# A change to a kernel

A Trainium2 kernel in raw Bass. Each change is traced through the code before it is run; then its result is given, and at the end why.

## The inputs

From the reference program:

~~~python
D_MODEL = 1024
BATCH = 1
SEQ = 256
DEPTH = 2
N_MIXERS = 2
N_SSM_LAYERS = (DEPTH + 1) // 2
N_ATT_LAYERS = DEPTH // 2
SSM_WIDTH = D_MODEL // 2
SSM_CH = 16
SSM_GROUPS = SSM_WIDTH // SSM_CH
SSM_STATE = 64
DT_MIN, DT_MAX = 1e-3, 1e-1
HEAD_DIM = 64
N_HEADS = D_MODEL // HEAD_DIM
N_KV_HEADS = N_HEADS // 4
KV_GROUP = N_HEADS // N_KV_HEADS
IDX_HEADS = max(4, D_MODEL // 128)
IDX_DIM = 64
TOPK_MAX = 256
Q_BLOCK = 128
ROPE_THETA = 10000.0
ATT_SPLITS = (N_HEADS * HEAD_DIM, N_KV_HEADS * HEAD_DIM, N_KV_HEADS * HEAD_DIM,
              IDX_HEADS * IDX_DIM, IDX_DIM, IDX_HEADS)
ATT_IN_COLS = sum(ATT_SPLITS)
D_FF = 4 * D_MODEL
NORM_EPS = 1e-6
DEPTH_2 = 1
SSD_EXPAND = 2
D_INNER = SSD_EXPAND * D_MODEL
SSD_HEAD_DIM = 64
SSD_HEADS = D_INNER // SSD_HEAD_DIM
SSD_GROUPS = 8
D_STATE = 128
SSD_CONV = 4
SSD_CHUNK = 128
SSD_CONV_DIM = D_INNER + 2 * SSD_GROUPS * D_STATE
SSD_NORM_GROUP = D_INNER // SSD_GROUPS
ATTN_WINDOWS = (128, 512, 2048)
ATTN_BLOCK = 128
def setup_inputs(seed=0):
    out = dict(first_inputs(seed))
    for name, value in second_inputs(seed + 1).items():
        if name != "x":
            out[name + "_2"] = value
    return out
def setup_inputs(seed=0):
    import zlib
    import numpy as np
    out = dict(_drawn_inputs(seed))
    spreads = {}
    factors = {'ssm_lam_re': 49.958,
     'norm1_g_2': 2.832,
     'ssd_conv_b_2': 8.0,
     'd_skip_2': 21.654,
     'ssd_norm_g_2': 4.318,
     'q_norm_g_2': 8.0,
     'k_norm_g_2': 8.0,
     'norm2_g_2': 3.214,
     'ffn_conv_b_2': 8.0}
    for name, (base, spread) in spreads.items():
        noise = np.random.default_rng([zlib.crc32(name.encode()), seed]).standard_normal(out[name].shape)
        drawn = base * np.exp(spread * noise) if base else spread * noise
        out[name] = __import__('jax').numpy.asarray(drawn.astype(out[name].dtype))
    for name, factor in factors.items():
        out[name] = (out[name] * factor).astype(out[name].dtype)
    return out
~~~

## The kernel

This version passes the check below. Parts that the changes do not touch are left out, as marked.

~~~python
import concourse.bass as bass
from concourse import mybir
from contextlib import ExitStack
import numpy as np
F32 = mybir.dt.float32
F32R = mybir.dt.float32r
BF16 = mybir.dt.bfloat16
I32 = mybir.dt.int32
ALU = mybir.AluOpType
ACT = mybir.ActivationFunctionType
AXIS = mybir.AxisListType
P = 128
SEQ = 256
TB = SEQ // P
D = 1024
KD = D // P
# ... lines 17 to 25 left out
NH, NKV, HD, IH, TOPK = 16, 4, 64, 8, 64
QW, KW, IW = NH * HD, NKV * HD, IH * HD
VOFF, QIOFF = QW + KW, QW + 2 * KW
KIOFF = QIOFF + IW
WIOFF = KIOFF + HD
ATT_COLS = WIOFF + IH
ATT_TAIL = ATT_COLS - 4 * 512
# ... lines 33 to 41 left out
DFF2 = 2816
FC = DFF2 // P
C_ID, C_SEL, C_PAR, C_IOTA, C_UU, C_GT, C_NEGT, C_CAUS, C_DIL, C_COS, C_SIN = (
    0, 128, 384, 388, 452, 708, 836, 964, 1092, 1860, 1988)
C_END = 2116
C_FIRST = C_UU
# ... lines 48 to 54 stand in the diff
N_S5, N_LATE = 3, 14
P_ATT, P_B2, P_SSD, P_WOUT2 = 37, 82, 111, 143
class Ring:
    def __init__(self):
        self.n, self.uses, self.off = 0, [0] * 4, 0
    def next(self):
# ... lines 61 to 70 left out
class Steps:
    def __init__(self, eng, sem):
        self.eng, self.sem, self.n, self.off = eng, sem, 0, 0
    def link(self, ins):
        ins.then_inc(self.sem, 1)
        self.n += 1
        self.eng.wait_ge(self.sem, self.off + self.n)
# ... lines 78 to 83 left out
def build(nc, ins, out):
    ctx = ExitStack()
    with ctx:
        def sb(name, shape, dt=F32):
            return ctx.enter_context(nc.sbuf_tensor(name, shape, dt))
        sems = {}
        def S(name):
            if name not in sems:
                sems[name] = ctx.enter_context(nc.semaphore(name))
            return sems[name]
        raw = sb("raw", [P, 2, 2, 1024])
        HI = sb("HI", [P, 4, 2048], F32R)
        LO = sb("LO", [P, 4, 2048], F32R)
        XH = sb("XH", [P, KD, SEQ], F32R)
        XL = sb("XL", [P, KD, SEQ], F32R)
        HH = sb("HH", [P, 2, 2, SEQ], F32R)
        HL = sb("HL", [P, 2, 2, SEQ], F32R)
        OH = HH[:, :, :, :].rearrange("p a b t -> p (a b) t")
        OL = HL[:, :, :, :].rearrange("p a b t -> p (a b) t")
# ... lines 103 to 113 left out
        id_bf = sb("id_bf", [P, P], BF16)
# ... lines 115 to 120 left out
        acc = ctx.enter_context(nc.psum_tensor("acc", [P, TB, D], F32))
        wk = ctx.enter_context(nc.psum_tensor("wk", [P, 4, 512], F32))
        accf = acc[:, :, :].rearrange("p a n -> p (a n)")
        def carve(at, *shape):
            n = int(np.prod(shape))
            v = arena[:, at:at + n]
            if len(shape) == 2:
                return v.rearrange("p (a b) -> p a b", a=shape[0])
            if len(shape) == 3:
                return v.rearrange("p (a b c) -> p a b c", a=shape[0], b=shape[1])
            return v
        ident = cst[:, C_ID:C_ID + P]
# ... lines 133 to 165 left out
        drow = sb("drow", [16, 32])
        dcol = sb("dcol", [32, 16])
        pair = sb("pair", [1, 64])
        pairb = sb("pairb", [P, 32])
        alog = sb("alog", [P, SH])
        dtb = sb("dtb", [P, SH])
# ... lines 172 to 178 stand in the diff
        kiT = carve(8336, SEQ)
        roped = carve(11152, TB, 2176)
        rope_i = carve(9616, 2, 576)
        rope_q, rope_k = y[:, 0, :].rearrange("p (u n) -> p u n", u=2), y[:, 1, 0:512].rearrange("p (u n) -> p u n", u=2)
        rel = carve(8592, 2, 512)
# ... lines 184 to 191 stand in the diff
        kT2 = carve(9216, 12, SEQ)
        p2 = carve(0, 3, 768)
        pT2 = [carve(2304, 768), gpost[:, 0:768]]
        sqh = y[:, :, :].rearrange("p b n -> p (b n)").rearrange("p (u m) -> p u m", u=2)
        g_ssd = carve(12288, TB, D)
# ... lines 197 to 228 left out
        small = sb("small", [P, 2, 4, 4])
        top8 = sb("top8", [P, 8])
        wi_s = sb("wi_s", [P, TB, IH])
# ... lines 232 to 237 left out
        aw_in, aw_out = kview(ins["att_w_in"][0]), kview(ins["att_w_out"][0])
# ... lines 239 to 241 left out
        def _(sp):
            ring = Ring()
            def load(a, b, shape):
                first = ring.n < 2
                s, _, piece = ring.next()
                rows_k, n = shape
                for part, src in zip("ab", (a, b)):
                    if not first:
                        sp.wait_ge(S(f"lo_{part}"), piece - 1)
                    dst = raw[:, s % 2, "ab".index(part), 0:rows_k * n]
                    sp.dma_start(dst.rearrange("p (k n) -> p k n", n=n), src).then_inc(S(f"loaded_{part}{s % 2}"), 16)
# ... lines 253 to 255 left out
            def chunk4(w, c0):
                for kk in (0, 4):
                    cs = bass.ds(c0, 512)
                    load(w[:, kk:kk + 2, cs], w[:, kk + 2:kk + 4, cs], (2, 512))
            def down(w, k0):
                load(w[:, bass.ds(k0, 1), :], w[:, bass.ds(k0 + 1, 1), :], (1, 1024))
# ... lines 262 to 275 left out
            for dst, src in late_loads(ins, rows, pair, alog, dtb, drow):
                sp.dma_start(dst, src).then_inc(S("late_in"), 16)
# ... lines 278 to 280 left out
            def mlp(layer):
                up(w1[layer], 0)
                with sp.Fori(0, (MC - 2) // 2) as i:
                    ring.enter(i, 1)
                    up(w1[layer], i * 512 + 256)
                    down(w2[layer], i * 4)
                    up(w1[layer], i * 512 + 512)
                    down(w2[layer], i * 4 + 2)
                ring.leave((MC - 2) // 2)
                up(w1[layer], (MC - 1) * 256)
                down(w2[layer], 2 * MC - 4)
                down(w2[layer], 2 * MC - 2)
# ... lines 293 to 300 stand in the diff
            for off in (Q2OFF, V2OFF, K2OFF):
                for c in range(3):
                    chunk4(w_in2, off + 512 * c)
                    if off == Q2OFF and c == 0:
                        narrow(w_in2, DTOFF, SH)
            for c in range(8):
                up(w_in2, GATEOFF + 256 * c)
            down(w_atp, 0)
# ... lines 309 to 353 left out
        def low_part(eng, tensor_tensor, ring, part, n):
# ... lines 355 to 357 left out
            eng.wait_ge(S(f"hi_{part}"), piece + 1)
            tensor_tensor(LO[:, s, cs], raw[:, s % 2, "ab".index(part), 0:m], HI[:, s, cs].bitcast(F32),
                          ALU.subtract).then_inc(S(f"lo_{part}"), 1)
        def rotate(eng, link, work, x, heads, tb, outs):
            r1, r2 = (work[:, u, 0:heads * HD].rearrange("p (a d) -> p a d", d=HD) for u in range(2))
            eng.tensor_tensor(r1, x, cosT[:, tb, :].unsqueeze(1).to_broadcast([P, heads, HD]), ALU.mult)
            eng.tensor_tensor(r2[:, :, 0:32], x[:, :, 32:64], sinT[:, tb, 0:32].unsqueeze(1).to_broadcast([P, heads, 32]),
                              ALU.mult)
            link(eng.tensor_tensor(r2[:, :, 32:64], x[:, :, 0:32],
                                   sinT[:, tb, 32:64].unsqueeze(1).to_broadcast([P, heads, 32]), ALU.mult))
# ... lines 368 to 375 stand in the diff
        @block.gpsimd
        def _(pool):
            ring = Ring()
            steps = Steps(pool, S("pool_step"))
            G = nc.gpsimd
            nc.gpsimd.memset(ones[:, :], 1.0)
            steps.link(G.memset(half[:, :], -0.5))
            def row_rstd(e):
                for tb in range(TB):
# ... lines 385 to 387 left out
                    G.tensor_tensor(rstd[:, cs], nv[:, cs], half[:, cs], ALU.pow).then_inc(S("rstd_ready"), 1)
            def upto(n):
                while ring.n <= n:
                    low_part(pool, nc.gpsimd.tensor_tensor, ring, "b", size(ring.n))
# ... lines 392 to 398 left out
            G.memset(cq5[:, :, :, :], 0.0).then_inc(S("zero5_ready"), 1)
# ... lines 400 to 406 left out
            for k in range(3):
                G.memset(m5[32 * k:32 * k + 32, :, 0:32 * (3 - k)], 0.0).then_inc(S("m5_zero"), 1)
# ... lines 409 to 412 left out
            upto(6)
            row_rstd(1)
            row_rstd(2)
            upto(8)
            upto(5)
            loop(7, 1, 9)
# ... lines 419 to 432 stand in the diff
            upto(P_ATT + 16)
            loop(7, 1, P_ATT + 17)
            upto(P_B2 + 1)
            row_rstd(7)
            row_rstd(8)
            upto(P_SSD + 5)
# ... lines 439 to 451 left out
        def _(pe):
            ring = Ring()
            mm = nc.tensor.matmul
            def arrived():
                s, _, piece = ring.next()
                pe.wait_ge(S("lo_a"), piece + 1)
                pe.wait_ge(S("lo_b"), piece + 1)
                return s
            def used(ins):
                ins.then_inc(S("piece_done"), 1)
            def three(o, lh, ll, rh, rl, start, stop, skip=False):
                mm(o, lh, rh, start=start, stop=False, skip_group_check=skip)
                mm(o, lh, rl, start=False, stop=False, skip_group_check=skip)
                return mm(o, ll, rh, start=False, stop=stop, skip_group_check=skip)
            def ch_major(s, bank, paired=False, norm=None):
                for j in range(2):
                    for k in range(KD):
                        w = (j * KD + k) * P if paired else k * 256 + j * P
                        if norm is not None and j == 0:
                            xT_wait(norm, 1, k)
# ... lines 472 to 478 stand in the diff
                        if norm is not None:
                            xT_wait(norm, tb, k0 + k)
                        if n < P and k % 4 == 0:
# ... lines 482 to 487 stand in the diff
                    mm(o, zero_bf[:, 0:P], zero_bf[:, :], start=True, stop=True, skip_group_check=True)
            def clear_acc():
                for q in range(4):
                    mm(accf[:, q * 512:(q + 1) * 512], zero_bf[:, 0:P], zero_bf[:, :], start=True, stop=False,
                       skip_group_check=True)
            def down(s, tiles, last_group, kt=2, first=False, norm=None):
                for tb in range(TB):
                    ts = slice(tb * P, (tb + 1) * P)
                    for kk in range(kt):
                        xh, xl = tiles(kk)
                        if norm is not None:
                            xT_wait(norm[0], tb, norm[1] + kk)
                        stop = last_group and kk == kt - 1
                        for lhs, w, begin, end in ((xh, HI, first and kk == 0, False), (xh, LO, False, False),
                                                   (xl, HI, False, stop)):
                            for n in range(2):
                                c = kk * 1024 + n * 512
                                last = mm(acc[:, tb, n * 512:(n + 1) * 512], lhs[:, ts], w[:, s, c:c + 512],
                                          start=begin, stop=end, skip_group_check=True)
                    if last_group and tb == 0:
                        last.then_inc(S("acc_first"), 1)
                return last
# ... lines 510 to 570 left out
            def kernels5():
# ... lines 572 to 577 left out
                mm(accf[0:32, 1536:2048], ident[0:32, 0:32], dd5.rearrange("p i n -> p (i n)"), start=False, stop=True,
                   skip_group_check=True).then_inc(S("kk_psum"), 1)
            def within(q):
                for a in range(4):
                    i = 4 * q + a
                    mm(accf[:, i * NC:(i + 1) * NC], m5[:, i, :], u5[:, i, :], start=(i % 8 == 0), stop=False,
                       skip_group_check=True)
            def carried(q):
                pe.wait_ge(S("x5_ready"), q + 1)
                for a in range(4):
                    i = 4 * q + a
                    for r in range(2):
                        last = mm(accf[:, i * NC + 1:(i + 1) * NC], cq5[:, r, i, :],
                                  lp[:, q, r, a * NC:(a + 1) * NC - 1], start=False, stop=(r == 1),
                                  skip_group_check=True)
# ... lines 593 to 646 left out
            def mlp(layer):
# ... lines 648 to 658 left out
                def turn(c):
# ... lines 660 to 665 left out
                turn(0)
                with pe.Fori(0, MC // 2 - 2) as i:
                    ring.enter(i, 1)
                    turn(i * 2 + 2)
                ring.leave(MC // 2 - 2)
                mlp_up(MC - 1, 1)
                mlp_down(MC - 2, 0)
# ... lines 673 to 684 stand in the diff
                for b, (tb, c) in enumerate(blocks):
                    last = nc.tensor.transpose(accf[:, (n % 2) * 512 + b * P:(n % 2) * 512 + (b + 1) * P],
                                               roped[:, tb, c:c + P], ident)
                last.then_inc(S("qkT_psum"), 1)
            def row4(tb, c):
                return [(tb, c + b * P) for b in range(4)]
            def index(job):
                tb, h0, nh = IJOBS[job]
                if job >= 2:
                    pe.wait_ge(S("rel_read"), job - 1)
                K = P * (tb + 1)
                for b in range(nh):
                    hd = h0 + 2 * b
                    hs = slice(64 * (hd % 2), 64 * (hd % 2) + 64)
# ... lines 699 to 751 stand in the diff
                if n >= 2:
                    pe.wait_ge(S("pT1_ready"), n - 1)
                for b in range(4):
                    last = nc.tensor.transpose(accf[:, (n % 2) * 512 + b * P:(n % 2) * 512 + (b + 1) * P],
                                               p1[:, n % 3, b * P:(b + 1) * P], ident)
                last.then_inc(S("pT1_psum"), 1)
            def weighted1(n):
                tb, h0, nh = JOBS1[n]
                pe.wait_ge(S("pT1_ready"), n + 1)
                if n >= 2:
# ... lines 762 to 788 stand in the diff
                j = c if c < 3 else c - 3
                pe.wait_ge(S("qk2_normed"), j + 1)
                for tb in range(TB):
                    n = TB * j + tb
                    if n >= 2:
# ... lines 794 to 799 left out
            for c in range(9):
# ... lines 801 to 808 left out
                for part in range(2):
                    s = arrived()
                    used(tok_major(s, lambda tb: wk[:, bank2(c) + tb, :], 4 * part, 4, 512, part == 0, part == 1,
                                   norm=4 if c == 0 else None))
# ... lines 813 to 823 left out
            def gate_half(c, tb):
# ... lines 825 to 829 left out
                for k in range(KD):
                    ts = slice(tb * P, (tb + 1) * P)
# ... lines 832 to 839 left out
            def scores2(n):
                hd, tb = JOBS2[n]
                K = P * (tb + 1)
                if n >= 2:
                    pe.wait_ge(S("s2_read"), n - 1)
                hs = slice(64 * (hd % 2), 64 * (hd % 2) + 64)
# ... lines 846 to 850 left out
            def transposed2(n):
                hd, tb = JOBS2[n]
# ... lines 853 to 858 left out
            def weighted2(n):
                hd, tb = JOBS2[n]
# ... lines 861 to 866 left out
                for b in range(nb):
                    gi, kb = b // (tb + 1), b % (tb + 1)
# ... lines 869 to 893 left out
            def decay_rows(g, par, m):
# ... lines 895 to 907 left out
                mm(wk[:, b, P:3 * P], a1, cst[:, C_UU:C_UU + 2 * P], start=False, stop=True,
                   skip_group_check=True).then_inc(S("L_psum"), 1)
# ... lines 910 to 1030 left out
        def _(act):
# ... lines 1032 to 1036 left out
            def load_gpre(n):
                src = (ins["norm_g"][0, 0], ins["norm_g"][0, 2], ins["norm_g"][1, 0], ins["norm_g"][1, 2],
# ... lines 1039 to 1043 left out
            def hi_next():
# ... lines 1045 to 1048 left out
                for j, part in enumerate("ab"):
                    act.wait_ge(S(f"loaded_{part}{s % 2}"), k * 32 + (16 * (s // 2) + 16))
                    A(HI[:, s, j * m:(j + 1) * m], raw[:, s % 2, j, 0:m], ACT.Copy).then_inc(S(f"hi_{part}"), 1)
            def hi_to(n):
                while ring.n <= n:
                    hi_next()
            def done(n):
                act.wait_ge(S("piece_done"), n + 1)
            squares_done = [0]
            def squares(src, tb, n, sem, count):
                act.wait_ge(S(sem), count)
# ... lines 1060 to 1064 left out
            def post(n, last_piece):
                for tb, (sem, count) in enumerate((("acc_first", n), ("piece_done", last_piece + 1))):
                    for n in range(2):
                        squares(acc, tb, n, sem, count)
# ... lines 1069 to 1072 left out
            def xT_high(n):
                for q in range(4):
                    tb, b = q // 2, q % 2
                    act.wait_ge(S("xT_psum"), 4 * n + q + 1)
                    A(XH[:, 4 * b:4 * b + 4, tb * P:(tb + 1) * P], wk[:, q, :].rearrange("p (k t) -> p k t", k=4),
                      ACT.Copy).then_inc(S("xT_hi"), 1)
# ... lines 1079 to 1086 left out
            A(pairb[:, 0:16], accf[:, P:P + 16], ACT.Copy).then_inc(S("cols_ready"), 1)
            act.wait_ge(S("cols_ready"), 1)
            A(sm5[:, 0, :], pairb[:, 0:16], ACT.Exp).then_inc(S("dt5_ready"), 1)
# ... lines 1090 to 1093 left out
            A(sm5[:, 11, :], sm5[:, 1, :], ACT.Exp).then_inc(S("mag5_ready"), 1)
# ... lines 1095 to 1101 left out
            for r in range(2):
                for par in range(2):
                    last = A(cpad[:, r, :, 64 * par:64 * par + 64], craw[:, r, :, :], ACT.Copy,
                             scale=cst[:, C_PAR + 2 * r + par:C_PAR + 2 * r + par + 1])
# ... lines 1106 to 1144 left out
            A(e5[:, :, 0, :], e5[:, :, 2, :], ACT.Sin, scale=float(-2 * np.pi), bias=sm5[:, 12, 0:1]).then_inc(S("turn5_abs"), 1)
            act.wait_ge(S("turn5_abs"), 2)
            A(e5[:, :, 2, :], e5[:, :, 0, :], ACT.Copy).then_inc(S("e5_ready"), 1)
            act.wait_ge(S("kk_psum"), 1)
            kk = accf[:, 1536:2048].rearrange("p (i n) -> p i n", n=32)
# ... lines 1150 to 1157 left out
            A(alog[:, :], alog[:, :], ACT.Exp).then_inc(S("alog_ready"), 1)
            for b in range(2):
# ... lines 1160 to 1167 left out
                A(XH[:, 2 * b:2 * b + 2, :], zf[:, 2 * b:2 * b + 2, :], ACT.Copy).then_inc(S("z_hi"), 1)
# ... lines 1169 to 1183 left out
            def mlp(layer, first):
# ... lines 1185 to 1197 left out
                def turn(c, piece):
# ... lines 1199 to 1205 left out
                with act.Fori(0, MC // 2 - 2) as i:
                    ring.enter(i, 1)
                    turn(i * 2 + 2, i * 4 + (first + 5))
                ring.leave(MC // 2 - 2)
                hi_to(first + 2 * MC)
                hidden(MC - 1, 1, first + 2 * MC - 3)
                hi_to(first + 2 * MC + 1)
                post(2 + 2 * layer, first + 2 * MC - 1)
# ... lines 1214 to 1225 stand in the diff
                A(dst, accf[:, (n % 2) * 512:(n % 2) * 512 + b * t].rearrange("p (b t) -> p b t", b=b), ACT.Copy)\
                    .then_inc(S("qkT_read"), 1)
            def index_relu(job):
                act.wait_ge(S("rel_psum"), job + 1)
                if job >= 2:
# ... lines 1231 to 1272 stand in the diff
                act.wait_ge(S("pT1_psum"), n + 1)
                A(pT1[:, n % 2, :], accf[:, (n % 2) * 512:(n % 2 + 1) * 512], ACT.Copy).then_inc(S("pT1_ready"), 1)
# ... lines 1275 to 1284 stand in the diff
            for n in range(N1 + 1):
                if n < N1:
# ... lines 1287 to 1292 stand in the diff
            hi_to(P_ATT + 14)
            post(3, P_ATT + 12)
            mlp(1, P_ATT + 13)
            pre(3)
            xT_high(4)
            def qk_evac(c):
                gcol = pcol(2, R_QG if c < 3 else R_KG)
                dst, t = (qT2 if c < 3 else kT2), c % 3
                for tb in range(TB):
                    n = TB * (c if c < 3 else c - 3) + tb
                    act.wait_ge(S("qkT2_psum"), n + 1)
                    A(dst[:, 4 * t:4 * t + 4, tb * P:(tb + 1) * P],
                      accf[:, (n % 2) * 512:(n % 2 + 1) * 512].rearrange("p (b t) -> p b t", b=4), ACT.Copy,
                      scale=gcol).then_inc(S("qkT2_read"), 1)
            for c in range(9):
# ... lines 1308 to 1319 left out
                if c == 0:
                    hi_to(last2(1) + 2)
                    act.wait_ge(S("sp_arg"), 1)
                    A(sp2[:, :, :], sp2[:, :, :], ACT.Exp).then_inc(S("sp_exp"), 1)
# ... lines 1324 to 1332 left out
            def exps2(n):
                hd, tb = JOBS2[n]
                act.wait_ge(S("m2_ready"), n + 1)
                s = p2[:, n % 3, 0:3 * P * (tb + 1)]
                A(s, s, ACT.Exp, bias=small[:, n % 2, 1, 0:1], scale=HD ** -0.5,
                  accum_out=small[:, n % 2, 2, 0:1]).then_inc(S("e2_ready"), 1)
            def copies2(n):
                hd, tb = JOBS2[n]
                w = 3 * P * (tb + 1)
                act.wait_ge(S("pT2_psum"), n + 1)
                A(pT2[n % 2][:, 0:w], accf[:, 0:w], ACT.Copy).then_inc(S("pT2_ready"), 1)
            def o2_high(j):
                hd, tb = JOBS2[2 * j + 1]
                act.wait_ge(S("o2_psum"), j + 1)
                A(OH[:, hd // 2, tb * P:(tb + 1) * P], accf[:, 1024:1024 + P], ACT.Copy).then_inc(S("o2_hi"), 1)
# ... lines 1348 to 1372 left out
            def decays(g, par, m):
# ... lines 1374 to 1377 left out
                for blk, c in ((0, 0), (1, 8), (2, 4)):
                    last = A(Lm[:, m, blk * P:(blk + 1) * P], wk[:, m % 2, blk * P:(blk + 1) * P], ACT.Exp,
                             bias=gpv[:, G_NB + c + m:G_NB + c + m + 1])
# ... lines 1381 to 1389 left out
            def y_high(g, par):
                act.wait_ge(S("yn_ready"), g - 1)
                A(HH[:, par, :, :], yn[:, :, :], ACT.Copy).then_inc(S("Y_hi"), 1)
# ... lines 1393 to 1453 left out
            first = P_WOUT2 + 4
# ... lines 1455 to 1462 left out
            def last_tap(c):
# ... lines 1464 to 1466 left out
                for j in range(2):
                    last = A(fconv[:, c % 2, j, :], wk[:, c % 4, j * SEQ:(j + 1) * SEQ], ACT.Identity,
                             bias=fpall[:, c, 4 * j + 3:4 * j + 4], scale=fpall[:, c, 4 * j + 2:4 * j + 3])
# ... lines 1470 to 1485 left out
        def _(dve):
# ... lines 1487 to 1490 left out
            TT, TS, STT = V.tensor_tensor, V.tensor_scalar, V.scalar_tensor_tensor
            def lo_next():
                low_part(dve, TT, ring, "a", size(ring.n))
            def lo_to(n):
                while ring.n <= n:
                    lo_next()
# ... lines 1497 to 1502 left out
            def done(n):
                dve.wait_ge(S("piece_done"), n + 1)
# ... lines 1505 to 1633 left out
            TT(dd5, ident[0:32, 0:32].unsqueeze(1).to_broadcast([32, ST, 32]),
               dcol[:, :].unsqueeze(2).to_broadcast([32, ST, 32]), ALU.mult).then_inc(S("dd5_ready"), 1)
# ... lines 1636 to 1640 left out
            TS(e5[:, :, 1, :], e5[:, :, 1, :], 0.4999999, -0.4999999, ALU.min, ALU.max).then_inc(S("turn5_ready"), 1)
# ... lines 1642 to 1672 left out
            def z_low(b):
                bs = slice(2 * b, 2 * b + 2)
                dve.wait_ge(S("z_hi"), b + 1)
                TT(XL[:, bs, :], zf[:, bs, :], XH[:, bs, :].bitcast(F32), ALU.subtract).then_inc(S("z_lo"), 1)
# ... lines 1677 to 1716 left out
            def mlp(layer, first):
# ... lines 1718 to 1720 left out
                def hidden(c, par):
# ... lines 1722 to 1724 left out
                    TT(HL[:, par, :, :], sq_b[:, par, :].rearrange("p (j t) -> p j t", j=2),
                       HH[:, par, :, :].bitcast(F32), ALU.subtract).then_inc(S("hid_lo"), 1)
# ... lines 1727 to 1738 left out
                steps.leave((MC - 2) // 2)
                lo_to(first + 2 * MC)
                hidden(MC - 1, 1)
                lo_to(first + 2 * MC + 1)
                post(2 * layer + 1, 3 + 4 * layer)
            mlp(0, 5)
# ... lines 1745 to 1766 stand in the diff
                sc, lf, kp = score[:, tb, 0:K], left[:, tb, 0:K], keep[:, tb, 0:K]
                for job, (jtb, h0, nh) in enumerate(IJOBS):
                    if jtb != tb:
                        continue
                    dve.wait_ge(S("rel_read"), job + 1)
                    for b in range(nh):
                        hd = h0 + 2 * b
                        r = rel[:, job % 2, b * K:(b + 1) * K]
                        w = wi_s[:, tb, hd:hd + 1]
                        ins_ = TS(sc, r, w, None, ALU.mult) if hd == 0 else STT(sc, r, w, sc, ALU.mult, ALU.add)
                        if b < nh - 1:
# ... lines 1778 to 1800 stand in the diff
                tb, h0, nh = JOBS1[n]
                K = P * (tb + 1)
                dve.wait_ge(S("e1_ready"), n + 1)
                link(V.reciprocal(small[:, n % 2, 3, 0:nh], small[:, n % 2, 2, 0:nh]))
                s = p1[:, n % 3, :].rearrange("p (a k) -> p a k", a=nh)
                TT(s, s, small[:, n % 2, 3, 0:nh].unsqueeze(2).to_broadcast([P, nh, K]), ALU.mult)\
                    .then_inc(S("p1_ready"), 1)
# ... lines 1808 to 1822 stand in the diff
                if n in (N1 - 2, N1 - 1):
                    lo_next()
                if n + 1 < N1:
                    normed1(n + 1)
                if n >= 2:
                    o1_low(n - 2)
            o1_low(N1 - 1)
# ... lines 1830 to 1834 left out
            def softplus():
# ... lines 1836 to 1841 left out
                TS(sp1[:, :, :], sp1[:, :, :], 0.0, None, ALU.max).then_inc(S("sp_arg"), 1)
# ... lines 1843 to 1881 left out
            def masked2(n):
                hd, tb = JOBS2[n]
                K = P * (tb + 1)
# ... lines 1885 to 1889 left out
                TT(s.rearrange("p (g k) -> p g k", g=3), wkf[:, o:o + 3 * K].rearrange("p (g k) -> p g k", g=3),
                   dilm[:, :, SEQ - K:SEQ], ALU.add).then_inc(S("s2_read"), 1)
# ... lines 1892 to 1895 left out
            def normed2(n):
                hd, tb = JOBS2[n]
# ... lines 1898 to 1900 left out
                TS(s, s, small[:, n % 2, 3, 0:1], None, ALU.mult).then_inc(S("p2_ready"), 1)
            def o2_low(j):
                hd, tb = JOBS2[2 * j + 1]
                ts = slice(tb * P, (tb + 1) * P)
# ... lines 1905 to 1928 left out
            V.memset(bcpad[:, :, 0:3], 0.0).then_inc(S("merged_attn"), 1)
# ... lines 1930 to 1956 left out
            def group_mean(g):
                dve.wait_ge(S("gn_psum"), g - 1)
                TS(gv_[:, :], wk[:, 3, 0:SEQ], 1.0 / 256, EPS, ALU.mult, ALU.add).then_inc(S("gn_read"), 1)
# ... lines 1960 to 1966 left out
            def y_low(g, par):
                dve.wait_ge(S("Y_hi"), g - 1)
                TT(HL[:, par, :, :], yn[:, :, :], HH[:, par, :, :].bitcast(F32), ALU.subtract).then_inc(S("Y_lo"), 1)
            def decayed(g):
                dve.wait_ge(S("CB_psum"), g)
                V.tensor_copy(cbs[:, :], wk[:, 3, 0:384]).then_inc(S("CB_read"), 1)
# ... lines 1973 to 2120 left out
        for part in range(2):
# ... lines 2122 to 2140 left out
        ts = slice(b * P, (b + 1) * P)
# ... lines 2142 to 2169 left out
~~~

## The check

Each version is built for the chip and then run in the instruction-level simulator with its race detector on. The run must end, and the outputs must be finite and agree with the reference within bounds. A version can fail by a data race, a semaphore race, a deadlock, NaN or inf, wrong values, a read of memory that it has not written, or a refusal by the build. The simulator fills memory that was never written with NaN and refuses most reads of bytes that still belong to an earlier tile. The race detector takes semaphore waits and drains, with what follows from them, as order. Queue order serves between TensorE's matmuls and transposes, except in the row-tile case below; on another engine it does not order a compute instruction's write after an earlier compute instruction's read, whatever the distance. It also counts as data races, when nothing orders them, two engines on one PSUM bank and 32-partition quadrant, reads included; two matmuls from different row tiles of one tiling mode into one bank and quadrant; and two Pool instructions in which different Q7 cores both read or both write the same 16 partitions, the cores being counted from each operand's start partition. A wait on an engine's compute instruction covers its earlier compute instructions. Most reads of SBUF or PSUM bytes last written under another tensor's name are refused, padding included.

## Change 1, to the kernel above

~~~diff
--- before.py
+++ after.py
@@ -48,7 +48,7 @@
 R_LR, R_LI, R_D = 0, 16, 32
 R_CB, R_FB, R_SN, R_QG, R_KG = 0, 32, 76, 92, 93
 ROWS = [32, 128, 94, 88, 44]
-JOBS1 = [(0, h0, 4) for h0 in (0, 1, 8, 9)] + [(1, h0, 2) for h0 in (0, 1, 4, 5, 8, 9, 12, 13)]
+JOBS1 = [(tb, h + h0, 4 - 2 * tb) for h in (0, 8) for tb, firsts in ((0, (0, 1)), (1, (0, 1, 4, 5))) for h0 in firsts]
 IJOBS = [(0, h0, 4) for h0 in (0, 1)] + [(1, h0, 2) for h0 in (0, 1, 4, 5)]
 JOBS2 = [(2 * pr + hh, tb) for pr in range(4) for tb in range(TB) for hh in range(2)]
 G_WX, G_WB, G_WC, G_BX, G_BB, G_BC, G_NG, G_D, G_DT, G_A, G_NB, G_END = 0, 8, 12, 16, 18, 19, 20, 22, 24, 32, 40, 52
@@ -172,7 +172,9 @@
         squared = carve(13312, 2, 512)
         relu_b = carve(0, 2, 512)
         sq_b = carve(1024, 2, 512)
-        pj = carve(0, TB, ATT_COLS)
+        v1 = carve(0, TB, KW)
+        p1 = carve(512, 3, 512)
+        pT1 = carve(2048, 2, 512)
         qT1 = carve(4240, 8, SEQ)
         kT1 = carve(6288, 4, SEQ)
         qiT = carve(7312, 4, SEQ)
@@ -184,8 +186,6 @@
         score = carve(9616, TB, SEQ)
         left = carve(10128, TB, SEQ)
         keep = carve(10640, SEQ).bitcast(BF16).rearrange("p (b t) -> p b t", b=TB)
-        p1 = carve(11152, 3, 512)
-        pT1 = carve(12688, 2, 512)
         qk2 = carve(0, TB, AW)
         v2 = carve(3072, TB, AW)
         qT2 = carve(6144, 12, SEQ)
@@ -293,8 +293,8 @@
             mlp(0)
             chunk4(aw_in, QIOFF)
             narrow(aw_in, KIOFF, ATT_TAIL)
-            for c in range(3):
-                chunk4(aw_in, 512 * c)
+            for c in (QW, 0, 512):
+                chunk4(aw_in, c)
             for k in range(0, KD, 2):
                 down(aw_out, k)
             mlp(1)
@@ -368,8 +368,10 @@
             for o in outs:
                 last = eng.tensor_tensor(o, r1, r2, ALU.add)
             return last
-        def heads_of(t, tb, c0, heads):
-            return t[:, tb, c0:c0 + heads * HD].rearrange("p (a d) -> p a d", d=HD)
+        def heads_of(t, c0, heads):
+            return t[:, c0:c0 + heads * HD].rearrange("p (a d) -> p a d", d=HD)
+        def o1_bank(n):
+            return accf[:, 1024 + (n % 2) * 512:1536 + (n % 2) * 512] if n < 6 else wk[:, n % 2, :]
         def doubled(tb, c0, heads):
             v = roped[:, tb, c0:c0 + heads * 2 * HD].rearrange("p (a u d) -> p a u d", u=2, d=HD)
             return [v[:, :, u, :] for u in range(2)]
@@ -419,14 +421,6 @@
             upto(P_ATT + 1)
             row_rstd(3)
             row_rstd(4)
-            upto(P_ATT + 7)
-            for c in range(2):
-                pool.wait_ge(S("pj_read"), 3 + c)
-                for tb in range(TB):
-                    rotate(G, steps.link, rope_q, heads_of(pj, tb, c * 512, 8), 8, tb, [heads_of(roped, tb, c * 512, 8)])\
-                        .then_inc(S("q_roped"), 1)
-                    pool.wait_ge(S("q_roped"), TB * c + tb + 1)
-                upto(P_ATT + 8)
             upto(P_ATT + 14)
             row_rstd(5)
             row_rstd(6)
@@ -472,7 +466,7 @@
                         last = three(wk[:, bank, j * SEQ:(j + 1) * SEQ], HI[:, s, w:w + P], LO[:, s, w:w + P],
                                      XH[:, k, :], XL[:, k, :], k == 0, k == KD - 1)
                 return last
-            def tok_major(s, outs, k0, kt, n, start, stop, norm=None):
+            def tok_major(s, outs, k0, kt, n, start, stop, norm=None, first=None):
                 for tb in range(TB):
                     for k in range(kt):
                         ts = slice(tb * P, (tb + 1) * P)
@@ -482,6 +476,8 @@
                             keep_busy(accf[:, 1536:2048], 1)
                         last = three(outs(tb), XH[:, k0 + k, ts], XL[:, k0 + k, ts], HI[:, s, k * n:(k + 1) * n],
                                      LO[:, s, k * n:(k + 1) * n], start and k == 0, stop and k == kt - 1)
+                    if tb == 0 and first:
+                        last.then_inc(S(first), 1)
                 return last
             def keep_busy(o, n):
                 for _ in range(n):
@@ -673,12 +669,10 @@
                 mlp_down(MC - 1, 1, True)
             mlp(0)
             norm_transpose(2, 20, 2)
-            def proj1(e, part):
-                if e >= 2 and part == 0:
-                    pe.wait_ge(S("pj_read"), e - 1)
+            def proj1(bank, part, norm=None):
                 s = arrived()
-                used(tok_major(s, lambda tb: wk[:, 2 * (e % 2) + tb, :], 4 * part, 4, 512, part == 0, part == 1,
-                               norm=2 if e == 0 else None))
+                used(tok_major(s, lambda tb: wk[:, bank + tb, :], 4 * part, 4, 512, part == 0, part == 1,
+                               norm=norm, first="pj_tb0" if part else None))
             def tile_transpose(n, blocks):
                 if n >= 2:
                     pe.wait_ge(S("qkT_read"), n - 1)
@@ -699,53 +693,55 @@
                     o = 1024 + (job % 2) * 512 + b * K
                     last = mm(accf[:, o:o + K], qiT[hs, hd // 2, tb * P:(tb + 1) * P], kiT[hs, 0:K], start=True, stop=True)
                 last.then_inc(S("rel_psum"), 1)
-            proj1(0, 0)
-            proj1(0, 1)
+            proj1(0, 0, 2)
+            proj1(0, 1, 2)
             s = arrived()
             used(tok_major(s, lambda tb: wk[:, 2 + tb, 0:ATT_TAIL], 0, KD, ATT_TAIL, True, True))
-            proj1(2, 0)
-            pe.wait_ge(S("i_roped"), 2)
+            pe.wait_ge(S("qi_roped"), 2)
+            proj1(0, 0)
             tile_transpose(0, row4(0, 1536))
             tile_transpose(1, row4(1, 1536))
+            pe.wait_ge(S("ki_roped"), 2)
             tile_transpose(2, [(0, 2048), (1, 2048)])
-            proj1(2, 1)
+            proj1(0, 1)
             pe.wait_ge(S("qkT_read"), 3)
             index(0)
             index(1)
-            proj1(3, 0)
+            proj1(2, 0)
             index(2)
             index(3)
-            proj1(3, 1)
+            proj1(2, 1)
             index(4)
             index(5)
+            pe.wait_ge(S("k_roped"), 2)
+            tile_transpose(3, row4(0, 1024))
+            tile_transpose(4, row4(1, 1024))
+            pe.wait_ge(S("v_read"), 1)
+            proj1(0, 0)
             pe.wait_ge(S("q_roped"), 2)
-            tile_transpose(3, row4(0, 0))
-            tile_transpose(4, row4(1, 0))
-            proj1(4, 0)
-            proj1(4, 1)
-            pe.wait_ge(S("q_roped"), 4)
-            tile_transpose(5, row4(0, 512))
-            tile_transpose(6, row4(1, 512))
-            keep_busy(wk[:, 2, :], 12)
-            pe.wait_ge(S("k_roped"), 2)
-            tile_transpose(7, row4(0, 1024))
-            tile_transpose(8, row4(1, 1024))
-            pe.wait_ge(S("qkT_read"), 9)
+            tile_transpose(5, row4(0, 0))
+            tile_transpose(6, row4(1, 0))
+            keep_busy(wk[:, 2, :], 4)
+            pe.wait_ge(S("qkT_read"), 7)
+            def late_queries():
+                pe.wait_ge(S("q_roped"), 4)
+                for tb in range(TB):
+                    for b in range(4):
+                        last = nc.tensor.transpose(wk[:, tb, b * P:(b + 1) * P], roped[:, tb, 512 + b * P:640 + b * P], ident)
+                last.then_inc(S("q1T_psum"), 1)
             def scores1(n):
                 tb, h0, nh = JOBS1[n]
                 K = P * (tb + 1)
-                if n >= 4:
-                    pe.wait_ge(S("e1_ready"), n - 3)
-                else:
-                    pe.wait_ge(S("keep_ready"), 1 + tb)
-                keep_busy(wk[:, n % 4, :], 2)
+                if n >= 2:
+                    pe.wait_ge(S("s1_read"), n - 1)
+                if h0 == 8:
+                    pe.wait_ge(S("q1T_read"), 1)
+                keep_busy(wk[:, 2 + n % 2, :], 1)
                 for b in range(nh):
                     hd = h0 + 2 * b
                     hs = slice(64 * (hd % 2), 64 * (hd % 2) + 64)
-                    o = wk[:, n % 4, b * K:(b + 1) * K]
-                    mm(o, id_bf[:, :], keep[:, tb, 0:K], start=True, stop=False, skip_group_check=True)
-                    last = mm(o, qT1[hs, hd // 2, tb * P:(tb + 1) * P], kT1[hs, hd // 4, 0:K], start=False, stop=True,
-                              skip_group_check=True)
+                    o = wk[:, 2 + n % 2, b * K:(b + 1) * K]
+                    last = mm(o, qT1[hs, hd // 2, tb * P:(tb + 1) * P], kT1[hs, hd // 4, 0:K], start=True, stop=True)
                 last.then_inc(S("s1_psum"), 1)
             def transposed1(n):
                 pe.wait_ge(S("p1_ready"), n + 1)
@@ -762,27 +758,49 @@
                     pe.wait_ge(S("o1_lo"), n - 1)
                 for b in range(nh):
                     hd = h0 + 2 * b
-                    o = 1024 + (n % 2) * 512 + b * P
+                    o = o1_bank(n)[64 * (hd % 2):64 * (hd % 2) + 64, b * P:(b + 1) * P]
                     for kb in range(tb + 1):
-                        last = mm(accf[64 * (hd % 2):64 * (hd % 2) + 64, o:o + P],
-                                  pj[:, kb, VOFF + (hd // 4) * 64:VOFF + (hd // 4) * 64 + 64],
+                        last = mm(o,
+                                  v1[:, kb, (hd // 4) * 64:(hd // 4) * 64 + 64],
                                   pT1[:, n % 2, (b * (tb + 1) + kb) * P:(b * (tb + 1) + kb + 1) * P],
                                   start=(kb == 0), stop=(kb == tb))
                 last.then_inc(S("o1_psum"), 1)
             N1 = len(JOBS1)
-            for n in range(3):
-                scores1(n)
+            scores1(0)
+            scores1(1)
+            proj1(0, 1)
+            pe.wait_ge(S("rel_read"), len(IJOBS))
+            def out_half(s, p, tb):
+                ts = slice(tb * P, (tb + 1) * P)
+                for kk in range(2):
+                    q = 2 * p + kk
+                    for lhs, w, begin in ((OH, HI, kk == 0 and p == 0), (OH, LO, False), (OL, HI, False)):
+                        for n in range(2):
+                            c = kk * 1024 + n * 512
+                            last = mm(acc[:, tb, n * 512:(n + 1) * 512], lhs[:, q, ts], w[:, s, c:c + 512],
+                                      start=begin, stop=False, skip_group_check=True)
+                return last
+            out_slots = []
             for n in range(N1 + 1):
-                if n + 3 < N1:
-                    scores1(n + 3)
+                if n + 2 < N1:
+                    scores1(n + 2)
                 if n < N1:
                     transposed1(n)
+                if n >= N1 - 1:
+                    if n == N1 - 1:
+                        pe.wait_ge(S("o1_lo"), N1 // 2)
+                    out_slots.append(arrived())
+                    out_half(out_slots[-1], n - N1 + 1, 1)
                 if n >= 1:
                     weighted1(n - 1)
-            pe.wait_ge(S("o1_lo"), len(JOBS1))
-            for p in range(4):
+                if n == 2:
+                    late_queries()
+            for p in range(2):
+                used(out_half(out_slots[p], p, 0))
+            pe.wait_ge(S("o1_lo"), N1)
+            for p in range(2, 4):
                 s = arrived()
-                used(down(s, lambda kk: (XH[:, 2 * p + kk, :], XL[:, 2 * p + kk, :]), p == 3, first=p == 0))
+                used(down(s, lambda kk: (XH[:, 2 * p + kk, :], XL[:, 2 * p + kk, :]), p == 3))
             mlp(1)
             norm_transpose(4, 20, 2)
             def qk_transpose(c):
@@ -1214,12 +1232,6 @@
             mlp(0, 5)
             pre(1)
             xT_high(2)
-            def evac1(e, last_piece):
-                done(last_piece)
-                c0, w = ((QIOFF, 512), (KIOFF, ATT_TAIL), (0, 512), (512, 512), (1024, 512))[e]
-                for tb in range(TB):
-                    last = A(pj[:, tb, c0:c0 + w], wk[:, 2 * (e % 2) + tb, 0:w], ACT.Copy)
-                last.then_inc(S("pj_read"), 1)
             def tile_evac(n, dst):
                 act.wait_ge(S("qkT_psum"), n + 1)
                 b, t = dst.shape[1], dst.shape[2]
@@ -1231,42 +1243,39 @@
                     act.wait_ge(S("rel_used"), job - 1)
                 A(rel[:, job % 2, :], accf[:, 1024 + (job % 2) * 512:1536 + (job % 2) * 512], ACT.Relu)\
                     .then_inc(S("rel_read"), 1)
-            hi_to(P_ATT + 4)
-            evac1(0, P_ATT + 1)
-            hi_to(P_ATT + 5)
-            evac1(1, P_ATT + 2)
             hi_to(P_ATT + 6)
             tile_evac(0, qiT[:, :, 0:P])
             tile_evac(1, qiT[:, :, P:SEQ])
             tile_evac(2, kiT[:, :].rearrange("p (b t) -> p b t", b=TB))
             hi_to(P_ATT + 7)
-            evac1(2, P_ATT + 4)
+            act.wait_ge(S("k_roped"), 2)
+            A(v1[:, :, :], wk[:, 0:2, KW:2 * KW], ACT.Copy).then_inc(S("v_read"), 1)
             index_relu(0)
             index_relu(1)
             hi_to(P_ATT + 8)
             index_relu(2)
             index_relu(3)
             hi_to(P_ATT + 9)
-            evac1(3, P_ATT + 6)
             index_relu(4)
             index_relu(5)
-            tile_evac(3, qT1[:, 0:4, 0:P])
-            tile_evac(4, qT1[:, 0:4, P:SEQ])
+            tile_evac(3, kT1[:, :, 0:P])
+            tile_evac(4, kT1[:, :, P:SEQ])
             hi_to(P_ATT + 10)
-            evac1(4, P_ATT + 8)
-            tile_evac(5, qT1[:, 4:8, 0:P])
-            tile_evac(6, qT1[:, 4:8, P:SEQ])
-            tile_evac(7, kT1[:, :, 0:P])
-            tile_evac(8, kT1[:, :, P:SEQ])
+            tile_evac(5, qT1[:, 0:4, 0:P])
+            tile_evac(6, qT1[:, 0:4, P:SEQ])
+            hi_to(P_ATT + 11)
+            def late_queries():
+                act.wait_ge(S("q1T_psum"), 1)
+                for tb in range(TB):
+                    last = A(qT1[:, 4:8, tb * P:(tb + 1) * P], wk[:, tb, :].rearrange("p (b t) -> p b t", b=4), ACT.Copy)
+                last.then_inc(S("q1T_read"), 1)
             def exps1(n):
                 tb, h0, nh = JOBS1[n]
                 K = P * (tb + 1)
                 act.wait_ge(S("m1_ready"), n + 1)
-                if n >= 3:
-                    act.wait_ge(S("pT1_psum"), n - 2)
                 for b in range(nh):
                     ks = slice(b * K, (b + 1) * K)
-                    last = A(p1[:, n % 3, ks], wk[:, n % 4, ks], ACT.Exp, bias=small[:, n % 2, 1, b:b + 1], scale=HD ** -0.5,
+                    last = A(p1[:, n % 3, ks], p1[:, n % 3, ks], ACT.Exp, bias=small[:, n % 2, 1, b:b + 1], scale=HD ** -0.5,
                              accum_out=small[:, n % 2, 2, b:b + 1])
                 last.then_inc(S("e1_ready"), 1)
             def copies1(n):
@@ -1275,10 +1284,10 @@
             def o1_high(n):
                 tb, h0, nh = JOBS1[n]
                 act.wait_ge(S("o1_psum"), n + 1)
-                o = 1024 + (n % 2) * 512
+                o = o1_bank(n)
                 hs = slice(64 * (h0 % 2), 64 * (h0 % 2) + 64)
-                A(XH[hs, h0 // 2:h0 // 2 + nh, tb * P:(tb + 1) * P],
-                  accf[hs, o:o + nh * P].rearrange("p (a t) -> p a t", t=P), ACT.Copy).then_inc(S("o1_hi"), 1)
+                A((OH if h0 < 8 else XH)[hs, h0 // 2:h0 // 2 + nh, tb * P:(tb + 1) * P],
+                  o[hs, 0:nh * P].rearrange("p (a t) -> p a t", t=P), ACT.Copy).then_inc(S("o1_hi"), 1)
             N1 = len(JOBS1)
             exps1(0)
             exps1(1)
@@ -1287,6 +1296,10 @@
                     copies1(n)
                 if n >= 2:
                     o1_high(n - 2)
+                if n == 1:
+                    hi_to(P_ATT + 12)
+                if n == 2:
+                    late_queries()
                 if n + 2 < N1:
                     exps1(n + 2)
             o1_high(N1 - 1)
@@ -1745,22 +1758,33 @@
             pre(2, 4)
             xT_low(2)
             lo_to(P_ATT + 4)
-            dve.wait_ge(S("pj_read"), 1)
+            def rotated(work, src, c0, heads, tb, outs, sem, n):
+                rotate(V, link, work, heads_of(src, c0, heads), heads, tb, outs).then_inc(S(sem), 1)
+                dve.wait_ge(S(sem), n)
+            def projected(n, tb, last_piece):
+                if tb == 0:
+                    dve.wait_ge(S("pj_tb0"), n)
+                else:
+                    done(last_piece)
             for tb in range(TB):
-                link(rotate(V, link, rope_i, heads_of(pj, tb, QIOFF, IH), IH, tb, [heads_of(roped, tb, 1536, IH)]))
-            lo_to(P_ATT + 5)
-            dve.wait_ge(S("pj_read"), 2)
+                projected(1, tb, P_ATT + 1)
+                rotated(rope_i, wk[:, tb, :], 0, IH, tb, [heads_of(roped[:, tb, :], 1536, IH)], "qi_roped", tb + 1)
+            done(P_ATT + 2)
+            link(TS(wi_s[:, :, :], wk[:, 2:4, HD:HD + IH], (IH ** -0.5) * (HD ** -0.5), None, ALU.mult))
             for tb in range(TB):
-                rotate(V, link, rope_i, heads_of(pj, tb, KIOFF, 1), 1, tb, doubled(tb, 2048, 1)).then_inc(S("i_roped"), 1)
-                dve.wait_ge(S("i_roped"), tb + 1)
-            link(TS(wi_s[:, :, :], pj[:, :, WIOFF:WIOFF + IH], (IH ** -0.5) * (HD ** -0.5), None, ALU.mult))
+                rotated(rope_i, wk[:, 2 + tb, :], 0, 1, tb, doubled(tb, 2048, 1), "ki_roped", tb + 1)
+            lo_to(P_ATT + 6)
+            def rotate_keys():
+                for tb in range(TB):
+                    projected(2, tb, P_ATT + 4)
+                    rotated(rope_k, wk[:, tb, :], 0, NKV, tb, doubled(tb, QW, NKV), "k_roped", tb + 1)
+            def rotate_queries(c):
+                for tb in range(TB):
+                    projected(3 + c, tb, P_ATT + 6 + 2 * c)
+                    rotated(rope_q, wk[:, 2 - 2 * c + tb, :], 0, 8, tb, [heads_of(roped[:, tb, :], c * 512, 8)],
+                            "q_roped", TB * c + tb + 1)
+            rotate_keys()
             lo_to(P_ATT + 7)
-            def rotate_keys():
-                dve.wait_ge(S("pj_read"), 5)
-                for tb in range(TB):
-                    rotate(V, link, rope_k, heads_of(pj, tb, QW, NKV), NKV, tb, doubled(tb, QW, NKV))\
-                        .then_inc(S("k_roped"), 1)
-                    dve.wait_ge(S("k_roped"), tb + 1)
             caus = cst[:, C_CAUS:C_CAUS + P]
             for tb in range(TB):
                 K = P * (tb + 1)
@@ -1778,23 +1802,29 @@
                             link(ins_)
                     ins_.then_inc(S("rel_used"), 1)
                     dve.wait_ge(S("rel_used"), job + 1)
-                    if job == 3:
-                        lo_to(P_ATT + 8)
                 link(TT(sc[:, K - P:K], sc[:, K - P:K], caus, ALU.add))
                 src = sc
                 for turn in range(TOPK // 8):
                     link(V.max(top8[:, :], src))
                     link(V.match_replace(lf, top8[:, :], src, TAKEN))
                     src = lf
-                    if tb == 1 and turn == 6:
-                        rotate_keys()
                 link(TS(kp, lf, -2e38, NEG, ALU.is_gt, ALU.mult))
-                TT(kp[:, K - P:K], kp[:, K - P:K], caus, ALU.add).then_inc(S("keep_ready"), 1)
+                link(TT(kp[:, K - P:K], kp[:, K - P:K], caus, ALU.add))
+                if tb == 0:
+                    lo_to(P_ATT + 9)
+                    rotate_queries(0)
+            lo_to(P_ATT + 10)
             def largest1(n):
                 tb, h0, nh = JOBS1[n]
+                K = P * (tb + 1)
                 dve.wait_ge(S("s1_psum"), n + 1)
-                link(V.tensor_reduce(small[:, n % 2, 0, 0:nh], wk[:, n % 4, :].rearrange("p (a k) -> p a k", a=nh),
-                                     AXIS.X, ALU.max))
+                if n >= 3:
+                    dve.wait_ge(S("pT1_psum"), n - 2)
+                s = p1[:, n % 3, :].rearrange("p (a k) -> p a k", a=nh)
+                TT(s, wk[:, 2 + n % 2, :].rearrange("p (a k) -> p a k", a=nh),
+                   keep[:, tb, 0:K].unsqueeze(1).to_broadcast([P, nh, K]), ALU.add).then_inc(S("s1_read"), 1)
+                dve.wait_ge(S("s1_read"), n + 1)
+                link(V.tensor_reduce(small[:, n % 2, 0, 0:nh], s, AXIS.X, ALU.max))
                 TS(small[:, n % 2, 1, 0:nh], small[:, n % 2, 0, 0:nh], -HD ** -0.5, None, ALU.mult)\
                     .then_inc(S("m1_ready"), 1)
             def normed1(n):
@@ -1808,15 +1838,17 @@
             def o1_low(n):
                 tb, h0, nh = JOBS1[n]
                 dve.wait_ge(S("o1_hi"), n + 1)
-                o = 1024 + (n % 2) * 512
+                o = o1_bank(n)
                 ts = slice(tb * P, (tb + 1) * P)
                 hs = slice(64 * (h0 % 2), 64 * (h0 % 2) + 64)
-                TT(XL[hs, h0 // 2:h0 // 2 + nh, ts], accf[hs, o:o + nh * P].rearrange("p (a t) -> p a t", t=P),
-                   XH[hs, h0 // 2:h0 // 2 + nh, ts].bitcast(F32), ALU.subtract).then_inc(S("o1_lo"), 1)
+                hi, lo = (OH, OL) if h0 < 8 else (XH, XL)
+                TT(lo[hs, h0 // 2:h0 // 2 + nh, ts], o[hs, 0:nh * P].rearrange("p (a t) -> p a t", t=P),
+                   hi[hs, h0 // 2:h0 // 2 + nh, ts].bitcast(F32), ALU.subtract).then_inc(S("o1_lo"), 1)
             N1 = len(JOBS1)
             largest1(0)
             largest1(1)
             normed1(0)
+            rotate_queries(1)
             for n in range(N1 + 1):
                 if n + 2 < N1:
                     largest1(n + 2)
~~~

### Trace

1. Hunks in order.
 - `JOBS1` becomes (0,0,4),(0,1,4),(1,0,2),(1,1,2),(1,4,2),(1,5,2), then the same with heads +8. There are still 12 jobs.
 - `pj` goes. `v1` is arena 0..511, `p1` 512..2047, `pT1` 2048..3071.
 - SP loads K/V (`QW`) before the two query chunks.
 - `heads_of` takes a 2-D view. `o1_bank` is acc banks 2,3 for n<6, else wk banks 0,1.
 - Pool loses the query rotation.
 - `tok_major` can increment `pj_tb0` after token block 0.
 - PE: new projection order, banks, waits, late query transposes, scores without the mask matmul, and early output halves.
 - ACT: `evac1` goes. `v1` copy, `late_queries`, in-place `exps1`, and OH for heads below 8.
 - DVE: rotates straight from PSUM, adds the mask, writes OL.

2. Piece numbers relative to P_ATT: QI 0,1; tail 2; KV 3,4; Q0 5,6; Q1 7,8; output 9..12. `projected(1, tb, P_ATT+1)`, `(2, …+4)`, `(3, …+6)`, `(4, …+8)` match. `pj_tb0` rises once per part-1 call: 1 QI, 2 KV, 3 Q0, 4 Q1. DVE reads the tb=0 bank while PE fills the tb=1 bank, so the banks differ.

3. Can PE overwrite wk 0,1 before DVE has read QI? `pe.wait_ge(S("qi_roped"), 2)` stands before the second `proj1(0, 0)`. KV is read by `rotate_keys` and by ACT `A(v1…, wk[:, 0:2, KW:2 * KW])`. PE waits `k_roped` 2 and `v_read` 1 before the Q1 `proj1(0, 0)`. ACT itself waits `k_roped` 2, so DVE and ACT do not share a bank then. KV columns 256..511 are V, as `VOFF = QW + KW` requires.

4. Banks 2,3 hold the tail (72 columns), then Q0. The tail is read by the `wi_s` TS (linked) and by two `ki_roped` rotations. PE waits `ki_roped` 2 before `proj1(2, 0)`. Q0 is read by `rotate_queries(0)` at `2 - 2*c + tb` = 2,3, and PE waits `q_roped` 2 before `keep_busy(wk[:, 2, :], 4)` and `scores1(0)`. Q1 (c=1) reads banks 0,1.

5. Rotation operands: x is in PSUM and cos/sin in SBUF, one PSUM input, on VectorE. The Trainium skill's PSUM page allows at most one PSUM tensor input to a VectorE instruction, and this keeps to it. Work areas: `rope_q` in y[:,0], `rope_k` in y[:,1,0:512]. Each `rotated` ends in `dve.wait_ge(S(sem), n)`, so the next r1/r2 write follows the earlier read. y's earlier transpose readers on PE precede the projections on which DVE waits.

6. Do the early loops deadlock? DVE does `lo_to(P_ATT+6)` before the keys. ACT's `hi_to(P_ATT+6)` needs piece 2 done at most, and PE gets that far. ACT `hi_to(+7)` needs piece 3, and PE runs it after `qi_roped`. DVE then reaches `lo_to(+7)`. In tb=0 it uses jobs 0,1, then `lo_to(+9)`. ACT `hi_to(+8)` and `hi_to(+9)` follow relu(1) and relu(3). relu(3) needs `rel_used` 2, already given; piece +9 needs lo +7, done, and piece 5, done by `proj1(2, 0)`.

7. `rotate_queries(0)` needs piece 6. PE gets there after index(3), which waits `rel_read` 2. Relu(4) waits `rel_used` 3, which DVE gives in tb=1 after the rotation; PE needs only `rel_read` 3 for index(4). DVE `lo_to(+10)` needs hi +10, which ACT issues after evacuating transposes 3,4; its slot needs piece 6. Hi +11 needs piece 7, and PE issues that before waiting for `q_roped`. No cycle.

8. `tile_transpose` counts: seven now (0..6), and ACT makes seven evacuations. `qkT_read` 7 covers them. Bank n%2 is guarded by `qkT_read` n-1. Transposes 3,4 read roped 1024..1535 (doubled keys), 5,6 columns 0..511.

9. Does `p1` collide with roped or MLP scratch? Roped is 11152..15503, no overlap. MLP `relu_b`/`sq_b` (0..2047) were last used before the projections. `largest1(n)` for n>=3 waits `pT1_psum` n-2, hence transpose n-3 has read the slot. First write is the DVE TT under `s1_read`, then a wait, then the reduce. ACT exponentiates in place after `m1_ready`.

10. `small[:, n%2]`: `largest1(n+2)` comes after `normed1(n)`, which waits `e1_ready` n+1, so ACT has read the bias and, through `m1_ready`, DVE's own earlier read is complete. `exps1(n+2)` waits `m1_ready` n+3, covering `normed1(n)`'s read of the sums. The reciprocal slot at the tail: `normed1(11)` waits `e1_ready` 12; ACT's `exps1(11)` follows `copies1(9)`, which waits `pT1_psum` 10, which needs `p1_ready` 10. Ordered.

11. `scores1(n)` writes wk 2+n%2 after `s1_read` n-1. Job head parity equals n%2 throughout (0,1,0,1,4,5,8,9,8,9,12,13), so each bank keeps one row tile; each group is a single start/stop matmul. Removing `keep_ready` leaves PE no longer reading keep: the add is on DVE after a linked `kp` write. Shapes [P,nh,K] agree: 4·128 or 2·256.

12. Late queries: PE n=2, after `weighted1(1)`, waits `q_roped` 4. DVE gives it before its loop, after `normed1(0)`. That needs only `exps1(0)` and piece 8, which PE runs after `scores1(1)`; lo +8 came from `lo_to(+9)`. ACT at n=2 waits `q1T_psum`, after `copies1(2)` and `o1_high(0)`, both already fed. Scores for h0==8 first occur at n=6 and wait `q1T_read` 1. The next write to wk 0 is `weighted1(6)`, later on PE.

13. `weighted1` into acc banks 2,3 follows `rel_read` 6. Later jobs wait `o1_lo` n-1, so same-bank jobs n-2 are read. ACT reads o1 first, DVE after `o1_hi`.

14. Early output: at n=11 PE waits `o1_lo` 6, exactly jobs 0..5, which fill OH/OL heads 0..7 for both token blocks and release acc banks 2,3. `out_half(…,1)` writes only those banks. Token block 0 uses acc banks 0,1, written after `weighted1(11)`, which waits `pT1_ready` 12, so all copies are out. Start occurs once per bank at p=0, and the last two pieces use XH 4..7 with `first` False. `acc_first` still rises once.

15. Does writing XH early hurt Q1's projection? `o1_high(6)` follows `o1_psum`, after piece 8 on PE. Pieces 9,10 need lo +10, done before the scores; ACT's `hi_to(+12)` needs lo +10 and piece 8. Two `lo_next` give +11,+12. Pieces 13,14 wait on 9,10, whose `used` comes without depending on them. The lines after DVE's loop are left out.

16. Weighing: banks, counts and slots all close. The riskiest new access is output accumulation in acc banks 2,3 while attention still runs. `pe.wait_ge(S("o1_lo"), N1 // 2)` closes it, with `o1_bank` moving later jobs to wk. The forecast is a pass, with leftover risk in the unprinted lines.

Verdict before the run: it passes the check (chance of passing: 85 in 100).

### Result

The version passed the check. It also gave the right result on a Trainium2 chip.

## Why change 1 passed

A near version failed with a data race:

~~~text
PsumBankConflict: PSUM bank conflict (core 0): PE WRITE(acc) and the earlier Activation READ(acc) both use PSUM bank 2, partitions 0-31, and nothing orders them: the earlier instruction is Activation instruction #360 and engine PE is only synchronized with Activation instructions through #359.
Prior Instruction I-7227 : ACT Activation wait:S[o1_psum]>=11 out=[dt.float32r@XH_set+1664:[[2048, 64], [256, 2], [1, 128]]] in=[dt.float32@acc_set+1024:[[2048, 64], [1, 256]], 0, 1, 0] func=ActivationFunctionType.Copy  update:S[o1_hi]++1
[cut]
~~~

From that version to this one:

~~~diff
--- before.py
+++ after.py
@@ -371,4 +371,6 @@
         def heads_of(t, c0, heads):
             return t[:, c0:c0 + heads * HD].rearrange("p (a d) -> p a d", d=HD)
+        def o1_bank(n):
+            return accf[:, 1024 + (n % 2) * 512:1536 + (n % 2) * 512] if n < 6 else wk[:, n % 2, :]
         def doubled(tb, c0, heads):
             v = roped[:, tb, c0:c0 + heads * 2 * HD].rearrange("p (a u d) -> p a u d", u=2, d=HD)
@@ -757,7 +759,7 @@
                 for b in range(nh):
                     hd = h0 + 2 * b
-                    o = 1024 + (n % 2) * 512 + b * P
+                    o = o1_bank(n)[64 * (hd % 2):64 * (hd % 2) + 64, b * P:(b + 1) * P]
                     for kb in range(tb + 1):
-                        last = mm(accf[64 * (hd % 2):64 * (hd % 2) + 64, o:o + P],
+                        last = mm(o,
                                   v1[:, kb, (hd // 4) * 64:(hd // 4) * 64 + 64],
                                   pT1[:, n % 2, (b * (tb + 1) + kb) * P:(b * (tb + 1) + kb + 1) * P],
@@ -769,4 +771,15 @@
             proj1(0, 1)
             pe.wait_ge(S("rel_read"), len(IJOBS))
+            def out_half(s, p, tb):
+                ts = slice(tb * P, (tb + 1) * P)
+                for kk in range(2):
+                    q = 2 * p + kk
+                    for lhs, w, begin in ((OH, HI, kk == 0 and p == 0), (OH, LO, False), (OL, HI, False)):
+                        for n in range(2):
+                            c = kk * 1024 + n * 512
+                            last = mm(acc[:, tb, n * 512:(n + 1) * 512], lhs[:, q, ts], w[:, s, c:c + 512],
+                                      start=begin, stop=False, skip_group_check=True)
+                return last
+            out_slots = []
             for n in range(N1 + 1):
                 if n + 2 < N1:
@@ -774,15 +787,19 @@
                 if n < N1:
                     transposed1(n)
+                if n >= N1 - 1:
+                    if n == N1 - 1:
+                        pe.wait_ge(S("o1_lo"), N1 // 2)
+                    out_slots.append(arrived())
+                    out_half(out_slots[-1], n - N1 + 1, 1)
                 if n >= 1:
                     weighted1(n - 1)
                 if n == 2:
                     late_queries()
-            pe.wait_ge(S("o1_lo"), N1 // 2)
-            for p in range(4):
-                if p == 2:
-                    pe.wait_ge(S("o1_lo"), N1)
+            for p in range(2):
+                used(out_half(out_slots[p], p, 0))
+            pe.wait_ge(S("o1_lo"), N1)
+            for p in range(2, 4):
                 s = arrived()
-                hi, lo, q = (OH, OL, p) if p < 2 else (XH, XL, p)
-                used(down(s, lambda kk: (hi[:, 2 * q + kk, :], lo[:, 2 * q + kk, :]), p == 3, first=p == 0))
+                used(down(s, lambda kk: (XH[:, 2 * p + kk, :], XL[:, 2 * p + kk, :]), p == 3))
             mlp(1)
             norm_transpose(4, 20, 2)
@@ -1268,8 +1285,8 @@
                 tb, h0, nh = JOBS1[n]
                 act.wait_ge(S("o1_psum"), n + 1)
-                o = 1024 + (n % 2) * 512
+                o = o1_bank(n)
                 hs = slice(64 * (h0 % 2), 64 * (h0 % 2) + 64)
                 A((OH if h0 < 8 else XH)[hs, h0 // 2:h0 // 2 + nh, tb * P:(tb + 1) * P],
-                  accf[hs, o:o + nh * P].rearrange("p (a t) -> p a t", t=P), ACT.Copy).then_inc(S("o1_hi"), 1)
+                  o[hs, 0:nh * P].rearrange("p (a t) -> p a t", t=P), ACT.Copy).then_inc(S("o1_hi"), 1)
             N1 = len(JOBS1)
             exps1(0)
@@ -1822,9 +1839,9 @@
                 tb, h0, nh = JOBS1[n]
                 dve.wait_ge(S("o1_hi"), n + 1)
-                o = 1024 + (n % 2) * 512
+                o = o1_bank(n)
                 ts = slice(tb * P, (tb + 1) * P)
                 hs = slice(64 * (h0 % 2), 64 * (h0 % 2) + 64)
                 hi, lo = (OH, OL) if h0 < 8 else (XH, XL)
-                TT(lo[hs, h0 // 2:h0 // 2 + nh, ts], accf[hs, o:o + nh * P].rearrange("p (a t) -> p a t", t=P),
+                TT(lo[hs, h0 // 2:h0 // 2 + nh, ts], o[hs, 0:nh * P].rearrange("p (a t) -> p a t", t=P),
                    hi[hs, h0 // 2:h0 // 2 + nh, ts].bitcast(F32), ALU.subtract).then_inc(S("o1_lo"), 1)
             N1 = len(JOBS1)
~~~

The weakest place is the output projection that starts while attention is unfinished. Its token-block-1 half, `out_half(out_slots[-1], n - N1 + 1, 1)`, writes acc banks 2 and 3 at n=11 and n=12. What keeps that right is `o1_bank`: jobs 0 to 5 use those banks, and jobs 6 to 11 use `wk[:, n % 2, :]`. Before n=11, `weighted1(9)` has already waited `o1_lo` 8, so every read of jobs 0 to 5 has ended.

The near version put all twelve jobs in acc banks 2 and 3, then ran `down` for p=0 after `pe.wait_ge(S("o1_lo"), N1 // 2)`. The message's `S[o1_psum]>=11` is job 10, (1, 12, 2): acc offset 1024, which is bank 2, and XH offset 6·256+128 = 1664, as printed. PE's strongest wait, in `weighted1(11)`, was `o1_lo` 10, covering jobs 0 to 9. ACT's job-10 read was therefore unordered with `down`'s write to bank 2. Job 11 and the DVE reads were likely exposed too.

The message supplies the rule that two engines on one bank and quadrant need order. The Trainium skill's PSUM page makes such a collision a hardware error. Token block 0 waits until after `weighted1(11)`, whose `pT1_ready` 12 shows the transposes in acc banks 0 and 1 were copied.

The trace in hindsight. Steps 13 and 14 decided it. Step 15's "done before the scores" is false: `scores1(0)` and `scores1(1)` have no wait on piece +10; `lo_to(P_ATT + 10)` precedes `largest1(0)` on DVE, and `arrived()` orders the pieces themselves. Step 16's "`pe.wait_ge(S("o1_lo"), N1 // 2)` closes it" over-credits: the near version had that wait and raced, and here `weighted1(9)` already waited 8. The `o1_bank` it adds is what closes it. The other recounted numbers hold. Step 15 names the lines after DVE's loop as left out. The pass settles, for the simulator, the risk that step 16 left in the unprinted lines; the chip result is reported separately.

To carry over. When an accumulation is moved ahead of the end of a loop, list the PSUM banks it writes and check that the producer's wait covers the last job still read there, or that later jobs were moved to other banks.
